# A change to a kernel

A Trainium2 kernel in raw Bass. Each change is traced through the code before it is run; then its result is given, and at the end why.

## The inputs

From the reference program:

~~~python
D_MODEL = 1024
BATCH = 1
SEQ = 512
DEPTH = 2
N_A_LAYERS = DEPTH // 2
N_B_LAYERS = DEPTH - N_A_LAYERS
LRU_WIDTH = D_MODEL
LRU_HEADS = 8
LRU_BLOCK = LRU_WIDTH // LRU_HEADS
CONV_WIDTH = 4
LRU_C = 8.0
HEAD_DIM = 64
N_HEADS = D_MODEL // HEAD_DIM
N_KV_GROUPS = 4
HEADS_PER_GROUP = N_HEADS // N_KV_GROUPS
CMP_BLOCK = 32
CMP_STRIDE = 16
CMP_HIDDEN = 256
SLC_BLOCK = 64
SLC_TOPK = 16
N_LOCAL_BLOCKS = 2
WINDOW = 512
Q_BLOCK = 128
ROPE_THETA = 10000.0
FFN_HIDDEN = ((8 * D_MODEL // 3 + 255) // 256) * 256
EPS = 1e-6
NEG = -1e30
FORCE = 1e30
GRID_W = 64
CTX_LEN = 256
ROPE_BASE = 10000.0
NEG_INF = -1e30
MLA_HEADS = 8
MLA_NOPE = 64
MLA_ROPE = 32
MLA_V = 64
MLA_Q_RANK = 256
MLA_KV_RANK = 128
MLA_IN = MLA_Q_RANK + MLA_KV_RANK + MLA_ROPE
NA_HEADS = 8
NA_KR_MAX = 8
NA_KC = 16
NA_CB = 16
NA_KB = 2 * NA_KC
SWA_HEADS = 16
SWA_KV_HEADS = 2
SWA_WINDOW = 128
SWA_BLOCK = 128
D_FF = (-(-8 * D_MODEL // 3) + 255) // 256 * 256
EVEN_IN = MLA_IN + 3 * NA_HEADS * HEAD_DIM
def setup_inputs(seed=0):
    out = dict(first_inputs(seed))
    for name, value in second_inputs(seed + 1).items():
        if name != "x":
            out[name + "_2"] = value
    return out
def setup_inputs(seed=0):
    import zlib
    import numpy as np
    out = dict(_drawn_inputs(seed))
    spreads = {}
    factors = {'a_norm': 4.243,
     'a_gate_b': 8.0,
     'kv_norm': 8.0,
     'k_norm': 8.0,
     'cmp_pos': 8.0,
     'cmp_b1': 26.198,
     'cmp_b2': 8.0,
     'b_norm': 8.0,
     'b_gate_b': 27.154,
     'q_norm': 8.0,
     'f_norm': 2.773,
     'mod_b_2': 3.047,
     'mla_q_norm_2': 8.0,
     'mla_kv_norm_2': 8.0,
     'mla_w_q_up_2': 2.728,
     'mla_w_uk_2': 2.822,
     'na_rel_bias_2': 64.0,
     'swa_sinks_2': 64.0,
     'odd_w_in_2': 7.365,
     'odd_w_out_2': 7.845}
    for name, (base, spread) in spreads.items():
        noise = np.random.default_rng([zlib.crc32(name.encode()), seed]).standard_normal(out[name].shape)
        drawn = base * np.exp(spread * noise) if base else spread * noise
        out[name] = jnp.asarray(drawn.astype(out[name].dtype))
    for name, factor in factors.items():
        out[name] = (out[name] * factor).astype(out[name].dtype)
    return out
~~~

## The kernel

This version passes the check below. Parts that the changes do not touch are left out, as marked.

~~~python
import numpy as np
import concourse.bass as bass
from concourse import mybir
from contextlib import ExitStack
F32 = mybir.dt.float32
F32R = mybir.dt.float32r
ALU = mybir.AluOpType
ACT = mybir.ActivationFunctionType
AX = mybir.AxisListType
NEG = -1e30
KB = 1024
def columns(widths):
# ... lines 13 to 19 left out
    ("causal", 128), ("band", 128), ("namask", 64), ("cos1", 512), ("sin1", 512),
    ("cosc", 32), ("sinc", 32), ("cmask", 128), ("valid", 1), ("eps", 1),
    ("cosm", 512), ("sinm", 512), ("coss", 512), ("sins", 512)])
VEC, VEC_N = columns([
# ... lines 24 to 30 stand in the diff
    def tensor_tensor(self, *a, **k):
        return lambda e: e.tensor_tensor(*a, **k)
    def scalar_tensor_tensor(self, *a, **k):
        return lambda e: e.scalar_tensor_tensor(*a, **k)
    def tensor_scalar(self, *a, **k):
        return lambda e: e.tensor_scalar(*a, **k)
# ... lines 37 to 44 left out
    def tensor_tensor_reduce(self, *a, **k):
        return lambda e: e.tensor_tensor_reduce(*a, **k)
# ... lines 47 to 50 left out
    def transpose(self, *a, **k):
        return lambda e: e.transpose(*a, **k)
# ... lines 53 to 55 left out
class Engine:
    def __init__(self, name, sem):
        self.name, self.sem, self.n, self.ops, self.seen = name, sem, 0, [], {}
    def wait(self, *tokens):
        for t in tokens:
            if t is None:
                continue
            if isinstance(t, list):
                self.wait(*t)
                continue
            sem, value = t
            if self.seen.get(id(sem), 0) < value:
                self.seen[id(sem)] = value
                self.ops.append(lambda e, sem=sem, value=value: e.wait_ge(sem, value))
    def do(self, fn, *after, inc=True):
        self.wait(*after)
        op = fn(LATER)
        if not inc:
            self.ops.append(op)
            return None
        self.n += 1
        self.ops.append(lambda e: op(e).then_inc(self.sem, 1))
        return (self.sem, self.n)
    def dma(self, dst, src, sem):
        self.ops.append(lambda e: e.dma_start(dst, src).then_inc(sem, 16))
# ... lines 81 to 87 left out
        self.ap, self.free, self.held = ap, [], False
class Ring:
    def __init__(self, aps):
        self.bufs, self.at = [Buffer(a) for a in aps], 0
    def take(self):
        for _ in self.bufs:
            b = self.bufs[self.at % len(self.bufs)]
            self.at += 1
            if not b.held:
                break
        assert not b.held
        b.held = True
        return b
def release(b, *tokens):
# ... lines 102 to 108 stand in the diff
        base = 16512
        top = [base]
        def at(name, off, shape, dt=F32):
            return nc.alloc_sbuf_tensor_at(name, shape, dt, offset=off)
        def new(name, shape, dt=F32):
            off = top[0]
            size = 4
            for s in shape[1:]:
                size *= s
            top[0] += (size + 31) // 32 * 32
            return at(name, off, shape, dt)
        Hh = new("H", [128, 8, 768])
        CON = new("CON", [128, CONST_N])
        VECS = new("VECS", [128, VEC_N])
        NR, NS, AHEAD = 4, 4, 3
        RAW = new("RAW", [128, NR, 1024])
        WH = new("WH", [128, NS, 1024], F32R)
        WL = new("WL", [128, NS, 1024], F32R)
        U0 = top[0]
        V0 = U0 + 48 * KB
# ... lines 129 to 136 stand in the diff
        assert top[0] <= 229344, top[0]
        UH, UL = at("UH", U0, [128, 8, 768], F32R), at("UL", U0 + 24 * KB, [128, 8, 768], F32R)
        UH5, UL5 = at("UH5", U0, [128, 8, 512], F32R), at("UL5", U0 + 16 * KB, [128, 8, 512], F32R)
        HH, HL = at("HH", V0, [128, 8, 768], F32R), at("HL", V0 + 24 * KB, [128, 8, 768], F32R)
        HH5, HL5 = at("HH5", V0, [128, 8, 512], F32R), at("HL5", V0 + 16 * KB, [128, 8, 512], F32R)
        TMP = at("TMP", T0, [128, 4, 768])
        ACC = at("ACC", T0 + 12 * KB, [128, 768])
        RS = at("RS", T0 + 15 * KB, [128, 768])
        PS = ctx.enter_context(nc.psum_tensor("PS", [128, 4096], F32))
        sems = {n: ctx.enter_context(nc.semaphore("s_" + n)) for n in ("pe", "dve", "act", "pool", "in", "vec", "out", "sh")}
        s_x = [ctx.enter_context(nc.semaphore(f"s_x{i}")) for i in range(8)]
        s_raw = [ctx.enter_context(nc.semaphore(f"s_raw{i}")) for i in range(NR)]
        s_rb = [ctx.enter_context(nc.semaphore(f"s_rb{i}")) for i in range(2)]
        pe, dve, act, pool = (Engine(n, sems[n]) for n in ("pe", "dve", "act", "pool"))
        sp = Engine("sp", None)
        lin = Ring([PS[:, 1024 * i:1024 * i + 1024] for i in range(3)])
        aux = Ring([PS[:, 3072 + 512 * i:3584 + 512 * i] for i in range(2)])
        tmps = Ring([TMP[:, i, :] for i in range(4)])
# ... lines 155 to 157 left out
        def vec(name, a=0, b=None):
            o, n = VEC[name]
            return VECS[:, o + a:o + (a + 1 if b is None else b)]
# ... lines 161 to 168 left out
        sp.dma(VECS[:, :], vecs, sems["vec"])
        TV = (sems["vec"], 16)
        for kt in range(8):
            sp.dma(Hh[:, kt, 0:512], xT[:, kt, :], s_x[kt])
        TIN = (sems["in"], 16)
# ... lines 174 to 176 left out
        def issue_dma():
# ... lines 178 to 189 left out
            sp.wait(raws[r].free)
            raw_n[r] += 16
            src = W[name][idx, :, 0:width]
            dst = RAW[:, r, 0:width]
# ... lines 194 to 197 left out
        def issue_split(j):
# ... lines 199 to 207 left out
            hi, lo, raw = WH[:, k, 0:w], WL[:, k, 0:w], RAW[:, s.r, 0:w]
            th = act.do(lambda e: e.activation(hi, raw, ACT.Copy), s.loaded, splits[k].free)
            tl = dve.do(lambda e: e.tensor_tensor(lo, raw, hi.bitcast(F32), ALU.subtract), s.loaded, th, splits[k].free)
# ... lines 211 to 213 left out
        def slab(name, idx, width=1024, split=True):
            j = state["use"]
            state["use"] += 1
            found.append((name, idx, width, split))
            if order is None:
                s = Slab()
                s.raw, s.hi, s.lo, s.loaded, s.ready = RAW[:, 0, :], WH[:, 0, :], WL[:, 0, :], None, []
                return s
            assert order[j] == (name, idx, width, split)
            while state["split"] < min(j + AHEAD + 1, len(order)):
                if order[state["split"]][3] and splits[state["nsplit"] % NS].held:
                    break
                while state["dma"] <= state["split"]:
                    before = state["dma"]
                    issue_dma()
                    if state["dma"] == before:
                        break
                if state["dma"] <= state["split"]:
                    break
                issue_split(state["split"])
                state["split"] += 1
            assert state["split"] > j
            return slabs[j]
        def done(s, token):
            if order is None:
                return
            if s.split:
                release(splits[s.k], token)
            else:
                release(raws[s.r], token)
                issue_dma()
        if order is not None:
# ... lines 246 to 252 stand in the diff
            mm(out, wh, xh, start, False)
            mm(out, wh, xl, False, False)
            return mm(out, wl, xh, False, stop, inc=inc)
        def linear(name, idx, K, X, ready, ranges):
            s = slab(name, idx, K * 128)
# ... lines 258 to 260 left out
            for kt in range(K):
                pe.wait(ready[kt])
                for a, b in ranges:
                    w = slice(kt * 128, kt * 128 + 128)
                    t = mm3(slot.ap[:, a:b], s.hi[:, w], s.lo[:, w], X[0](kt, a, b), X[1](kt, a, b),
                            kt == 0, kt == K - 1, inc=kt == K - 1 and b == ranges[-1][1])
            done(s, t)
            return slot, t
        def linear_many(tiles, K, X, ready, ranges):
# ... lines 270 to 280 left out
            for (s, slot), t in zip(ss, ts):
                done(s, t)
            return {tile: (slot, t) for tile, (_, slot), t in zip(tiles, ss, ts)}
        def by_tile(hi, lo):
            return (lambda kt, a, b: hi[:, kt, a:b]), (lambda kt, a, b: lo[:, kt, a:b])
        T512, T768 = [(0, 512)], [(0, 512), (512, 768)]
        def split_to(src, hi, lo, shift, *after):
            if shift is None:
                th = act.do(lambda e: e.activation(hi, src, ACT.Copy), *after)
                tl = dve.do(lambda e: e.tensor_tensor(lo, src, hi.bitcast(F32), ALU.subtract), th, *after)
            else:
                th = act.do(lambda e: e.activation(hi, src, ACT.Identity, bias=shift), *after)
                tl = dve.do(lambda e: e.scalar_tensor_tensor(lo, src, shift, hi.bitcast(F32), ALU.add, ALU.subtract), th, *after)
            return [th, tl]
        Ht = [[(s_x[kt], 16)] for kt in range(8)]
        class Norm:
            def __init__(self, N, free):
                self.N, self.n, self.t, self.free = N, 0, None, free
            def add(self, kt):
                N = self.N
                if self.n == 0:
                    self.t = act.do(lambda e: e.activation(ACC[:, 0:N], Hh[:, kt, 0:N], ACT.Square), Ht[kt], self.free)
                else:
                    b = tmps.take()
                    t = act.do(lambda e: e.activation(b.ap[:, 0:N], Hh[:, kt, 0:N], ACT.Square), Ht[kt], b.free)
                    if self.n == 7:
                        self.tail = (b, t)
                    else:
                        self.t = pool.do(lambda e: e.tensor_tensor(ACC[:, 0:N], ACC[:, 0:N], b.ap[:, 0:N], ALU.add), t, self.t)
                        release(b, self.t)
                self.n += 1
            def rstd(self):
                N = self.N
# ... lines 314 to 316 left out
                for a in range(0, N, 512):
                    mm(slot.ap[:, a:min(a + 512, N)], con("ones"), ACC[:, a:min(a + 512, N)], True, False)
                pe.wait(tb)
                for a in range(0, N, 512):
                    t = mm(slot.ap[:, a:min(a + 512, N)], con("ones"), b.ap[:, a:min(a + 512, N)], False, True, inc=True)
                release(b, t)
                self.read = t
                t = act.do(lambda e: e.activation(RS[:, 0:N], slot.ap[:, 0:N], ACT.Ln, bias=con("eps"), scale=1.0 / 1024), t, rs_free)
                release(slot, t)
                self.t = act.do(lambda e: e.activation(RS[:, 0:N], RS[:, 0:N], ACT.Exp, scale=-0.5), t)
                return self.t
        rs_free = []
        acc_free = []
        def logexp():
            act.do(lambda e: e.preload_act_table_set("natural_log_exp_and_others"), inc=False)
        def apply_norm(t, X, gain, shift, free, parts):
            ready = []
            for kt in range(8):
                toks = []
                b = tmps.take()
                for p, (a, z) in enumerate(parts):
                    td = dve.do(lambda e: e.scalar_tensor_tensor(b.ap[:, a:z], Hh[:, kt, a:z], gain(kt, p), RS[:, a:z],
                                                                 ALU.mult, ALU.mult), Ht[kt], t, b.free)
                    toks += split_to(b.ap[:, a:z], X[0](kt, a, z), X[1](kt, a, z), shift and shift(kt, p), td, free)
                release(b, *toks)
# ... lines 342 to 380 stand in the diff
        def residual(slot, t, m, parts, gate):
            toks = []
            for p, (a, z) in enumerate(parts):
                if gate is None:
                    toks.append(dve.do(lambda e: e.tensor_tensor(Hh[:, m, a:z], slot.ap[:, a:z], Hh[:, m, a:z], ALU.add), t, Ht[m]))
                else:
                    toks.append(dve.do(lambda e: e.scalar_tensor_tensor(Hh[:, m, a:z], slot.ap[:, a:z], gate(m, p), Hh[:, m, a:z],
                                                                        ALU.mult, ALU.add), t, Ht[m]))
            release(slot, *toks)
            Ht[m] = toks
        def ffn(layer_name, X, ready, parts, N, gate, step, norm):
            ranges = T768 if N == 768 else T512
            Hd = (HH, HL) if N == 768 else (HH5, HL5)
            j = 0
            hfree = []
            name = layer_name + "_in"
            first = linear_many([(name, 0), (name, 22), (name, 1)], 8, X, ready, ranges)
            def up(i):
                return first.pop((name, i)) if (name, i) in first else linear(name, i, 8, X, ready, ranges)
            for c, n in enumerate((8, 7, 7)):
                hid = []
                for i in range(n):
                    g, tg = up(j)
                    u, tu = up(22 + j)
                    b1, b2 = tmps.take(), tmps.take()
                    ta = act.do(lambda e: e.activation(b1.ap[:, 0:N], g.ap[:, 0:N], ACT.Silu), tg, b1.free)
                    release(g, ta)
                    tm = dve.do(lambda e: e.tensor_tensor(b2.ap[:, 0:N], b1.ap[:, 0:N], u.ap[:, 0:N], ALU.mult), ta, tu, b2.free)
                    release(u, tm)
                    release(b1, tm)
                    toks = split_to(b2.ap[:, 0:N], Hd[0][:, i, 0:N], Hd[1][:, i, 0:N], None, tm, hfree)
                    release(b2, *toks)
                    hid.append(toks)
                    step()
                    j += 1
                for m in range(8):
                    slot, t = linear(layer_name + "_out", c * 8 + m, n, by_tile(*Hd), hid, ranges)
                    residual(slot, t, m, parts, gate)
                    if c == 2 and norm is not None:
                        norm.add(m)
                    step()
                hfree = [pe.last()]
        parts5 = [(0, 512)]
        act.wait(TV)
        dve.wait(TV)
        N0 = Norm(512, None)
        for kt in range(8):
# ... lines 428 to 434 left out
        X5 = by_tile(UH5, UL5)
        ready = apply_norm(t, X5, lambda kt, p: vec("a_norm", kt), None, None, parts5)
# ... lines 437 to 452 left out
        t = dve.do(lambda e: e.tensor_scalar(s1, lam, -1.0, 0.0, ALU.mult, ALU.max), t)
        t = dve.do(lambda e: e.tensor_tensor(s4, s4, s1, ALU.add), t)
        NSPt = dve.do(lambda e: e.tensor_scalar(NSP, s4, -8.0, None, ALU.mult), t)
        masks_t = [act.do(lambda e: e.activation(IDR[:, :], con("ident"), ACT.Copy)),
                   act.do(lambda e: e.activation(CAUR[:, :], con("causal"), ACT.Copy))]
        xrt = []
        first = linear_many([("a_in", 8 + m) for m in range(3)], 8, X5, ready, T512)
        for m in range(8):
            slot, t = first[("a_in", 8 + m)] if m < 3 else linear("a_in", 8 + m, 8, X5, ready, T512)
            b = tmps.take()
            tz = dve.do(lambda e: e.memset(b.ap[:, 0:3], 0.0), b.free)
            tc = act.do(lambda e: e.activation(b.ap[:, 3:515], slot.ap[:, 0:512], ACT.Copy), t, b.free)
            release(slot, tc)
            o = XR[:, m, :]
            t = dve.do(lambda e: e.tensor_scalar(o, b.ap[:, 0:512], vec("conv_w", m), vec("conv_b", m), ALU.mult, ALU.add), tz, tc)
            for k in (1, 2, 3):
# ... lines 469 to 482 stand in the diff
        SG = at("SG", U0 + 32 * KB, [128, 8, 512])
        gt = [[], []]
        for k, dst in enumerate((RG, IG)):
            s = slab("gate_w", k, 1024, False)
            pe.wait(s.loaded)
            for m in range(8):
                slot = lin.take()
                t = mm(slot.ap[:, 0:512], s.raw[:, m * 128:m * 128 + 128], XR[:, m, :], True, True, slot.free, xrt[m], inc=True)
                ta = act.do(lambda e: e.activation(dst[:, m, :], slot.ap[:, 0:512], ACT.Sigmoid, bias=vec("gate_b", 8 * k + m)), t, ufree)
                release(slot, ta)
                gt[k].append(ta)
            done(s, t)
        act.do(lambda e: e.preload_act_table_set("exp_and_others"), inc=False)
        st = []
        for m in range(8):
            th = tmps.take()
# ... lines 499 to 502 left out
            t4 = dve.do(lambda e: e.scalar_tensor_tensor(SG[:, m, :], SG[:, m, :], 1.0, th.ap[:, 0:512], ALU.add, ALU.mult), t3)
            release(th, t4)
            t5 = pool.do(lambda e: e.tensor_tensor(IG[:, m, :], IG[:, m, :], XR[:, m, :], ALU.mult), gt[1][m], xrt[m])
# ... lines 506 to 510 left out
        for m in range(8):
            t2, t4, t5 = st[m]
            t = act.do(lambda e: e.activation(SG[:, m, :], SG[:, m, :], ACT.Sqrt, scale=-1.0), t4)
            t = dve.do(lambda e: e.tensor_tensor(SG[:, m, :], SG[:, m, :], IG[:, m, :], ALU.mult), t, t5)
            b = tmps.take()
            t = dve.do(lambda e: e.tensor_tensor_scan(b.ap[:, 0:512], RG[:, m, :], SG[:, m, :], 0.0, ALU.mult, ALU.add), t, t2, b.free)
            t = dve.do(lambda e: e.tensor_tensor(b.ap[:, 0:512], b.ap[:, 0:512], Y[:, m, :], ALU.mult), t, tY[m])
# ... lines 518 to 537 stand in the diff
        barrier()
        ready = apply_norm(t, X5, lambda kt, p: vec("kv_norm", kt), None, None, parts5)
        KH = [at("KHs", V0, [128, 4, 512], F32R), at("KHw", V0 + 16 * KB, [128, 4, 512], F32R)]
        KL = [at("KLs", V0 + 8 * KB, [128, 4, 512], F32R), at("KLw", V0 + 24 * KB, [128, 4, 512], F32R)]
        VT = at("VT", V0 + 32 * KB, [128, 4, 512])
        OST = at("OST", V0 + 40 * KB, [128, 1024])
# ... lines 544 to 565 left out
        def key_pair(x, t, g, kh, kl):
            toks = []
            for r, o, k in ((LO, HI, g), (HI, LO, g + 1)):
                th = act.do(lambda e: e.activation(kh(r, k), x[r, :], ACT.Copy), t)
                toks.append(act.do(lambda e: e.activation(kh(o, k), x[r, :], ACT.Copy), t))
                tl = dve.do(lambda e: e.tensor_tensor(kl(r, k), x[r, :], kh(r, k).bitcast(F32), ALU.subtract), t, th)
                toks.append(dve.do(lambda e: e.tensor_copy(kl(o, k), kl(r, k).bitcast(F32)), tl))
            return toks
        def query(x, t, r, q2, *free):
            o = HI if r == LO else LO
            th = act.do(lambda e: e.activation(q2(r), x(r), ACT.Copy), t, *free)
            tl = dve.do(lambda e: e.tensor_tensor(q2(o), x(r), q2(r).bitcast(F32), ALU.subtract), t, th, *free)
            return [th, tl]
        def head_norm_rope(slot, t, gain, out, use):
# ... lines 580 to 583 left out
            t2 = mm(ps.ap[:, 0:512], con("blk"), b.ap[:, 0:512], True, True, ps.free, t1, inc=True)
            t3 = act.do(lambda e: e.activation(b.ap[:, 0:512], ps.ap[:, 0:512], ACT.Ln, bias=con("eps"), scale=1.0 / 64), t2)
            release(ps, t3)
            t3 = act.do(lambda e: e.activation(b.ap[:, 0:512], b.ap[:, 0:512], ACT.Exp, scale=-0.5), t3)
            t4 = dve.do(lambda e: e.scalar_tensor_tensor(b.ap[:, 0:512], slot.ap[:, 0:512], gain, b.ap[:, 0:512], ALU.mult, ALU.mult), t3)
# ... lines 589 to 593 left out
        first = linear_many([("kv", 4), ("kv", 5), ("kv", 6)], 8, X5, ready, T512)
        def k_tiles():
            for br in range(2):
                for i in range(2):
                    m = 4 + 2 * br + i
# ... lines 599 to 605 stand in the diff
            KC = KCB[kv]
            for i in range(2):
                slot, t = linear("kv", 2 * kv + i, 8, X5, ready, T512)
                for h in range(2):
                    rows = slice(64 * h, 64 * h + 64)
                    g = 2 * i + h
# ... lines 612 to 618 stand in the diff
        pe.wait(s0.free, s1_.free, ready[7])
        for j in range(4):
            s = slab("kv_v", j)
            pe.wait(s.ready)
            for i in range(2):
                kt = 2 * j + i
                w = slice(512 * i, 512 * i + 512)
                for q in range(4):
                    tk = slice(128 * q, 128 * q + 128)
                    mm(accs[q], UH5[:, kt, tk], s.hi[:, w], kt == 0, False)
# ... lines 629 to 635 stand in the diff
        release(s1_, tb)
        vtt = tb
        readyb = apply_norm(rsT, X5, lambda kt, p: vec("b_norm", kt), None, [pe.last()], parts5)
        cmp_t = []
        for kv in range(2):
            KC = KCB[kv]
            hidt = []
            bias = []
            for mt in range(2):
                acc, ab = lin.take(), aux.take()
                pe.wait(acc.free, ab.free, kct[kv])
                for half in range(2):
                    s = slab("cmp_w1", kv * 4 + mt * 2 + half, 1024, False)
                    pe.wait(s.loaded)
                    for k8 in range(8):
                        k = half * 8 + k8
                        w = s.raw[:, k8 * 128:k8 * 128 + 128]
                        mm(acc.ap[:, 0:124].rearrange("p (g n) -> p g n", g=4), w, KC[:, :, 2 * k:2 * k + 16 * 30 + 1:16], k == 0, k == 15)
                        t = mm(ab.ap[:, 0:1], w, vec("cmp_pos", 16 * kv + k), k == 0, k == 15, inc=k8 == 7)
                    done(s, t)
                bb = SM[:, 48 + 2 * kv + mt:49 + 2 * kv + mt]
                tb = dve.do(lambda e: e.tensor_tensor(bb, ab.ap[:, 0:1], vec("cmp_b1", 2 * kv + mt), ALU.add), t)
                release(ab, tb)
# ... lines 659 to 665 stand in the diff
            pe.wait(s.loaded, ps.free, hidt)
            if kv == 0:
                for mt in range(2):
                    t = mm(ps.ap[LO, 0:124], s.raw[:, 64 * mt:64 * mt + 64], HID[:, mt, 0:124], mt == 0, mt == 1, inc=mt == 1)
                done(s, t)
                x, sq = tmps.take(), tmps.take()
                N = 124
                t = dve.do(lambda e: e.tensor_scalar(x.ap[LO, 0:N], ps.ap[LO, 0:N], vec("cmp_b2k")[LO, :], None, ALU.add), t, x.free)
                release(ps, t)
                t1 = act.do(lambda e: e.activation(sq.ap[LO, 0:N], x.ap[LO, 0:N], ACT.Square), t, sq.free)
                p2 = lin.take()
                t1 = mm(p2.ap[LO, 0:N], con("blk")[LO, 0:64], sq.ap[LO, 0:N], True, True, p2.free, t1, inc=True)
                logexp()
                t1 = act.do(lambda e: e.activation(sq.ap[LO, 0:N], p2.ap[LO, 0:N], ACT.Ln, bias=con("eps")[LO, :], scale=1.0 / 64), t1)
# ... lines 680 to 701 left out
            else:
# ... lines 703 to 709 left out
                for g in range(4):
                    for h in range(4):
                        vbt.append(dve.do(lambda e: e.tensor_tensor(VBD[32 * h:32 * h + 31, g, 64 * h:64 * h + 64],
                                                                    ps.ap[0:31, 64 * g:64 * g + 64], vec("cmp_b2v", 0, 64)[0:31, :], ALU.add), t, tz))
                release(ps, vbt[-1])
        ready = readyb
        acc_free = [norm.read]
        QG = SM[:, 56:57]
        dve.wait(kc_read)
        tq = dve.do(lambda e: e.tensor_scalar(QG, vec("q_norm"), 0.125, None, ALU.mult), TV)
        dve.wait(tq)
        logexp()
        qt = []
        def q_tiles():
# ... lines 724 to 730 stand in the diff
        t = act.do(lambda e: e.activation(b.ap[:, 0:512], slot.ap[:, 0:512], ACT.Sigmoid, bias=vec("gb")), t, b.free)
        release(slot, t)
        ps = aux.take()
# ... lines 734 to 736 left out
        tg = dve.do(lambda e: e.tensor_copy(GA[:, :, :], ps.ap.rearrange("p (q c) -> p q c", q=4)[:, :, 0:48]), tt, acc_free, norm.t)
# ... lines 738 to 750 left out
        def attention(rings, unit):
# ... lines 752 to 760 left out
            lo = unit.spans[0][0]
            for i, (a, z) in enumerate(unit.spans):
                te = act.do(lambda e: e.activation(b.ap[:, a - lo:z - lo], sl.ap[:, a:z], ACT.Exp, bias=st[:, i:i + 1],
                                                   accum_out=st[:, 4 + i:5 + i]), t, b.free)
# ... lines 765 to 769 left out
            for j, (col, v, oc, first, last) in enumerate(unit.blocks):
                tt = pe.do(lambda e: e.transpose(tp.ap[:, 128 * j:128 * j + 128], b.ap[:, col - lo:col - lo + 128], con("ident")),
                           inc=j in (3, nb - 1))
# ... lines 773 to 776 left out
            half = min(nb * 128, 512)
# ... lines 778 to 787 left out
            for j, (col, v, oc, first, last) in enumerate(unit.blocks):
                to = mm(o.ap[:, oc[0]:oc[1]], pt.ap[:, 128 * j:128 * j + 128], v, first, last, inc=j == nb - 1)
# ... lines 790 to 793 left out
        class Unit:
# ... lines 795 to 797 left out
            def scale(self, r, t):
                return t
        def rings(P, PT):
            return (Ring([b.ap for b in lin.bufs[0:2]]), Ring([lin.bufs[2].ap]), Ring(P), Ring(PT), Ring([b.ap for b in aux.bufs]))
# ... lines 802 to 809 stand in the diff
                    u = Unit()
                    st_c = stat()
                    def cmp_unit(q=q, g=g, st=st_c):
                        sl = RNG[0].take()
                        pe.wait(sl.free)
                        for h in range(4):
# ... lines 816 to 818 left out
                            t = mm(sl.ap[:, 32 * h:32 * h + 32], Q2[:, q, hd, :], KCL[:, g, :], False, True, inc=h == 3)
# ... lines 820 to 823 left out
                        t = dve.do(lambda e: e.tensor_tensor(bv, sv, con("cmask", 32 * q, 32 * q + 32).unsqueeze(1).to_broadcast([128, 4, 32]), ALU.add), t, b.free)
# ... lines 825 to 854 left out
                    for h0 in range(0, 4, per):
# ... lines 856 to 876 left out
                        def scale(r, t, q=q, hd=heads[0], per=per):
# ... lines 878 to 880 left out
                        def finish(o, r, t, q=q, g=g, places=places):
                            for n, (hd, br, c) in enumerate(places):
                                dst = OST[:, 64 * hd:64 * hd + 64]
# ... lines 884 to 890 left out
        def flush(q, nm, src, dst, t):
            toks = []
            for m0 in range(0, nm, 4):
# ... lines 894 to 896 left out
                hi, lo = dst(m0)
                sv = tp.ap[:, 0:512].rearrange("p (m n) -> p m n", m=4)
                if lo is None:
                    last = [act.do(lambda e: e.activation(hi, sv, ACT.Copy), tt)]
                else:
                    last = split_to(sv, hi, lo, None, tt)
# ... lines 903 to 906 left out
        qx = []
        for i in range(8):
            toks = []
# ... lines 910 to 916 stand in the diff
        pe.wait(masks_t)
        pipeline(nsa_units())
        OX = outputs_of(Q2)
        barrier()
        norm = Norm(512, None)
# ... lines 922 to 930 stand in the diff
        barrier()
# ... lines 932 to 948 stand in the diff
        KR = at("KR", V0 + 9 * KB, [128, 768])
        NQ = at("NQ", V0 + 12 * KB, [128, 4, 768])
        NK = at("NK", V0 + 24 * KB, [128, 4, 768])
        NV = at("NV", V0 + 36 * KB, [128, 6, 512])
        first = linear_many([("e_in", 4), ("e_in", 5), ("e_in", 6)], 8, X, ready, T768)
        for i in range(8):
            slot, t = first[("e_in", 4 + i)] if i < 3 else linear("e_in", 4 + i, 8, X, ready, T768)
            if i < 4:
                t = act.do(lambda e: e.activation(NQ[:, i, :], slot.ap[:, 0:768], ACT.Copy, scale=0.125), t)
# ... lines 958 to 961 left out
        pe.wait([s.free for s in ss])
# ... lines 963 to 1022 left out
        QRS = at("QRS", U0 + 42 * KB, [128, 2, 768], F32R)
        QLH, QLL = at("QLH", U0 + 12 * KB, [128, 2, 768], F32R), at("QLL", U0 + 18 * KB, [128, 2, 768], F32R)
        KRS, TH = at("KRS", V0 + 3 * KB, [128, 768], F32R), at("TH", T0 + 9 * KB, [128, 768], F32R)
        CKH, CKL = at("CKH", V0 + 6 * KB, [128, 768], F32R), at("CKL", V0 + 9 * KB, [128, 768], F32R)
        CT = at("CT", V0, [128, 6, 128])
        for half in range(2):
            s = slab("q_up", half, 768, False)
            pe.wait(s.loaded)
# ... lines 1031 to 1056 left out
        tk = dve.do(lambda e: e.tensor_tensor(KRS[HI, :], KR[HI, :], TH[HI, :].bitcast(F32), ALU.subtract), tb)
        tb = act.do(lambda e: e.activation(TH[:, :], CKV[:, :], ACT.Copy), tk)
        tl = dve.do(lambda e: e.tensor_tensor(CKL[:, :], CKV[:, :], TH[:, :].bitcast(F32), ALU.subtract), tb, tk, ta)
        th = act.do(lambda e: e.activation(CKH[:, :], TH[:, :].bitcast(F32), ACT.Copy), tl, ctt)
        uk = slab("mla_w", 0, 1024, False)
        pe.wait(uk.loaded, ctt, ta, tk, tl, th)
# ... lines 1063 to 1069 left out
        def mla_head(h):
# ... lines 1071 to 1082 left out
            th = act.do(lambda e: e.activation(QRS[blk(j), i, :], src, ACT.Copy), ql.free)
# ... lines 1084 to 1088 left out
        def mla_units():
            nxt = mla_head(0)
            for h in range(8):
                ql, tq = nxt
                for q in range(6):
# ... lines 1094 to 1112 left out
                    def finish(o, r, t, q=q, h=h):
                        dst = OS2[:, q, :]
                        t = dve.do(lambda e: e.tensor_scalar(dst, o[:, 0:128], r[:, 0:1], None, ALU.mult), t, ots2["free"])
# ... lines 1116 to 1139 left out
        NB = at("NB", U0 + 24 * KB, [128, 2, 14, 64])
        N2 = at("N2", V0, [128, 2, 768], F32R)
        NKH = at("NKH", V0 + 6 * KB, [128, 2, 768], F32R)
        NKL = [at("NKL0", U0 + 44 * KB, [128, 768], F32R), at("NKL1", T0 + 12 * KB, [128, 768], F32R)]
        RNG = rings([TMP[:, 0, :], TMP[:, 1, :], TMP[:, 3, :]], [TMP[:, 2, :], RS[:, :]])
        nh_free = [[], []]
        def na_head(h):
# ... lines 1147 to 1150 left out
            th = act.do(lambda e: e.activation(NKH[r, i, :], k, ACT.Copy), nh_free[i])
            toks.append(act.do(lambda e: e.activation(NKH[o, i, :], k, ACT.Copy), nh_free[i]))
            tl = dve.do(lambda e: e.tensor_tensor(NKL[i][r, :], k, NKH[r, i, :].bitcast(F32), ALU.subtract), th, nh_free[i])
# ... lines 1154 to 1158 left out
        def na_units():
            nxt = na_head(0)
            for h in range(8):
                i = h % 2
                tq = nxt
                sp.wait(nb_free[i])
                nbn[i] += 16
                sp.dma(NB[:, i, :, :], relb[h], s_rb[i])
                tb = pool.do(lambda e: e.tensor_tensor(NB[:, i, :, :], NB[:, i, :, :], con("namask").unsqueeze(1).to_broadcast([128, 14, 64]), ALU.add),
                             (s_rb[i], nbn[i]))
                for q in range(6):
# ... lines 1170 to 1182 left out
                    def maxes(ap, m, t, q=q, i=i, tb=tb):
# ... lines 1184 to 1187 left out
                        bias = NB[:, i, j:j + 8, :].rearrange("p r c -> p (r c)")
                        t1 = dve.do(lambda e: e.tensor_tensor_reduce(out=ap[:, 0:512], in0=ap[:, 0:512], in1=bias, scale=1.0, scalar=-3e38,
                                                                     op0=ALU.add, op1=ALU.max, accum_out=s8[:, 0:1]), t, tb)
                        nb_free[i] = [t1]
                        t2 = dve.do(lambda e: e.tensor_reduce(s8[:, 1:2], ap[:, 512:768], AX.X, ALU.max), t)
                        return dve.do(lambda e: e.tensor_scalar(m, s8[:, 0:1], s8[:, 1:2], -1.0, ALU.max, ALU.mult), t1, t2)
                    def finish(o, r, t, q=q, h=h):
                        return dve.do(lambda e: e.tensor_scalar(NBC[:, q, 64 * h:64 * h + 64], o[:, 0:64], r[:, 0:1], None, ALU.mult), t)
# ... lines 1196 to 1198 left out
                        nxt = na_head(h + 1)
        pipeline(na_units())
        t = dve.last()
# ... lines 1202 to 1211 stand in the diff
        for m in range(8):
            slot, t = linear("e_out", m, 8, by_tile(HH, HL), ready, T768)
            residual(slot, t, m, parts, gate(2, 0))
            norm.add(m)
        logexp()
        t = norm.rstd()
        acc_free = [norm.read]
        barrier()
        ready = apply_norm(t, X, lambda kt, p: mod(0, 4, kt, p), lambda kt, p: mod(0, 3, kt, p), None, parts)
        norm = Norm(768, acc_free)
        ffn("g0", X, ready, parts, 768, gate(5, 0), lambda: None, norm)
        logexp()
        t = norm.rstd()
        acc_free = [norm.read]
        barrier()
        ready = apply_norm(t, X, lambda kt, p: mod(1, 1, kt, p), lambda kt, p: mod(1, 0, kt, p), None, parts)
# ... lines 1228 to 1231 left out
        OST = at("OST2", V0 + 40 * KB, [128, 1024])
# ... lines 1233 to 1312 left out
        norm = Norm(512, None)
# ... lines 1314 to 1321 left out
        ready = apply_norm(t, X5, lambda kt, p: mod(1, 4, kt, p), lambda kt, p: mod(1, 3, kt, p), None, parts5)
        norm = Norm(512, acc_free)
# ... lines 1324 to 1327 left out
        for kt in range(8):
            b = Hh[:, kt, 0:512]
            td = dve.do(lambda e: e.scalar_tensor_tensor(b, b, vec("final", kt), RS[:, 0:512], ALU.mult, ALU.mult), t, Ht[kt])
            sp.wait(td)
            nout += 16
            sp.dma(outT[:, kt, :], b, sems["out"])
        sp.wait((sems["out"], nout))
# ... lines 1335 to 1344 left out
def build_consts():
    f = np.float32
    C = np.zeros((128, CONST_N), f)
    def put(name, a):
        o, n = CONST[name]
        C[:, o:o + n] = a
# ... lines 1351 to 1391 left out
    def axial(dim):
        half = dim // 2
# ... lines 1394 to 1396 left out
        rows, cols = tok // 64, tok % 64
# ... lines 1398 to 1405 left out
def kernel(**inputs):
# ... lines 1407 to 1410 left out
    I = {k: _np.asarray(v) for k, v in inputs.items()}
    f = _np.float32
    def km(w):
        K, M = w.shape
        return w.reshape(K // 128, 128, M // 128, 128).transpose(2, 1, 0, 3).reshape(M // 128, 128, K)
    def kn(w):
        return w.reshape(4, 2, 128, 512).transpose(0, 2, 1, 3).reshape(4, 128, 1024)
    def out_chunks(w):
# ... lines 1419 to 1421 left out
        for c, n in enumerate((8, 7, 7)):
            out[c, :, :, :n * 128] = a[k:k + n].transpose(2, 1, 0, 3).reshape(8, 128, n * 128)
            k += n
        return out.reshape(24, 128, 1024)
    W = {}
    W["a_in"], W["a_out"] = km(I["a_w_in"][0]), km(I["a_w_out"][0])
    W["gate_w"] = I["a_gate_w"][0].transpose(0, 2, 1, 3).reshape(2, 128, 1024)
    kv = I["kv_w"].reshape(1024, 6, 256)
    W["kv"] = km(_np.concatenate([kv[:, j] for j in (0, 1, 2, 4)], axis=1))
    W["kv_v"] = kn(_np.concatenate([kv[:, 3], kv[:, 5]], axis=1))
    w1 = I["cmp_w1"].reshape(2, 2, 8, 128, 2, 128)
    W["cmp_w1"] = w1.transpose(0, 4, 1, 3, 2, 5).reshape(8, 128, 1024)
    W["cmp_w2"] = I["cmp_w2"].reshape(2, 2, 128, 64).transpose(0, 2, 1, 3).reshape(2, 128, 128)
    W["b_in"] = km(_np.pad(I["b_w_in"][0], ((0, 0), (0, 80))))
    W["b_out"] = km(I["b_w_out"][0])
    for n, (a, b) in {"f": ("f_w_in", "f_w_out"), "g": ("ffn_w_gate_up_2", "ffn_w_down_2")}.items():
# ... lines 1438 to 1444 stand in the diff
    qu = I["mla_w_q_up_2"][0].reshape(256, 8, 96)
    qu = _np.concatenate([qu[:, :, :64].reshape(256, 512), qu[:, :, 64:].reshape(256, 256)], axis=1)
    W["q_up"] = qu.reshape(2, 128, 2, 3, 128).transpose(2, 1, 3, 0, 4).reshape(2, 128, 768)
    uk = I["mla_w_uk_2"][0].transpose(0, 2, 1).reshape(4, 128, 128).transpose(1, 0, 2).reshape(128, 512)
    uv = I["mla_w_uv_2"][0].transpose(1, 0, 2).reshape(128, 512)
    W["mla_w"] = _np.concatenate([uk, uv], axis=1)[None]
    W["e_out"] = km(I["even_w_out_2"][0])
    W["o_in"] = km(I["odd_w_in_2"][0])
    W["o_out"] = km(I["odd_w_out_2"][0])
    V = _np.zeros((128, VEC_N), f)
    def put(name, a):
        o, n = VEC[name]
        V[:, o:o + n] = a
    def cols(a):
        return a.reshape(-1, 128).T
    def twice(a):
        return _np.concatenate([a, a], axis=-1).reshape(-1, 128).T
    put("a_norm", cols(I["a_norm"]))
    put("conv_w", cols(I["a_conv_w"]))
    put("conv_b", cols(I["a_conv_b"]))
    put("gate_b", cols(I["a_gate_b"]))
    put("lam", cols(I["a_lambda"]))
    put("kv_norm", cols(I["kv_norm"]))
    put("k_norm", twice(I["k_norm"]))
    put("cmp_b1", cols(I["cmp_b1"]))
    put("cmp_b2k", twice(I["cmp_b2"][0]))
    put("cmp_b2v", _np.broadcast_to(I["cmp_b2"][1], (128, 64)))
    put("cmp_pos", cols(I["cmp_pos"]))
    put("b_norm", cols(I["b_norm"]))
    put("gb", _np.pad(I["b_gate_b"][0], (0, 80))[:, None])
    put("q_norm", twice(I["q_norm"]))
    put("f_norm", cols(I["f_norm"]))
    put("mod_b", cols(I["mod_b_2"]))
    put("mq_norm", cols(I["mla_q_norm_2"]))
# ... lines 1479 to 1491 stand in the diff
        a = _np.ascontiguousarray(a)
# ... lines 1493 to 1499 stand in the diff
    program(nc, Wd, *args, out, order)
    r = _run(nc, [arrays], core_ids=[0])
    return _np.ascontiguousarray(r.results[0]["out_0"].transpose(1, 0, 2).reshape(1024, 512).T)[None]
~~~

## The check

Each version is built for the chip and then run in the instruction-level simulator with its race detector on. The run must end, and the outputs must be finite and agree with the reference within bounds. A version can fail by a data race, a semaphore race, a deadlock, NaN or inf, wrong values, a read of memory that it has not written, or a refusal by the build. The simulator fills memory that was never written with NaN and refuses most reads of bytes that still belong to an earlier tile.

## Change 1, to the kernel above

~~~diff
--- before.py
+++ after.py
@@ -24,7 +24,7 @@
     ("a_norm", 8), ("conv_w", 32), ("conv_b", 8), ("gate_b", 16), ("lam", 8), ("kv_norm", 8),
     ("k_norm", 3), ("cmp_b1", 4), ("cmp_b2k", 1), ("cmp_b2v", 64), ("cmp_pos", 32), ("b_norm", 8),
     ("gb", 1), ("q_norm", 1), ("f_norm", 16), ("mod_b", 96), ("mq_norm", 2), ("mkv_norm", 1),
-    ("sinks", 16), ("final", 8), ("c", 16)])
+    ("sinks", 16), ("final", 8)])
 class Later:
     def activation(self, *a, **k):
         return lambda e: e.activation(*a, **k)
@@ -102,7 +102,7 @@
     b.free, b.held = list(tokens), False
 class Slab:
     pass
-def program(nc, W, consts, vecs, xT, ctxT, relb, outT, order):
+def program(nc, W, consts, vecs, xT, ctxT, relb, cond, outT, order):
     found = []
     ctx = ExitStack()
     with ctx:
@@ -129,8 +129,6 @@
         T0 = V0 + 48 * KB
         top[0] = T0 + 18 * KB
         MOD = new("MOD", [128, 96, 2])
-        CS = new("CS", [128, 8, 2])
-        CSS = new("CSS", [128, 8, 4], F32R)
         SM = new("SM", [128, 120])
         KCH, KCL = new("KCH", [128, 4, 32], F32R), new("KCL", [128, 4, 32], F32R)
         IDR, CAUR = new("IDR", [128, 128], F32R), new("CAUR", [128, 128], F32R)
@@ -246,7 +244,7 @@
             for _ in range(NR):
                 issue_dma()
         sp.dma(CON[:, :], consts, sems["in"])
-        sp.dma(Hh[:, :, 512:768], ctxT, sems["sh"])
+        sp.dma(Hh[:, :, 512:768], cond, sems["sh"])
         def mm(out, l, r, start, stop, *after, inc=False):
             return pe.do(lambda e: e.matmul(out, l, r, start=start, stop=stop), *after, inc=inc)
         def mm3(out, wh, wl, xh, xl, start, stop, inc=False):
@@ -342,39 +340,36 @@
                 ready.append(toks)
             rs_free[:] = [dve.last()]
             return ready
-        t = act.do(lambda e: e.activation(CS[:, :, :], vec("c", 0, 16).rearrange("p (k v) -> p k v", v=2), ACT.Silu), TV)
-        th = act.do(lambda e: e.activation(CSS[:, :, 0:2], CS[:, :, :], ACT.Copy), t)
-        tl = dve.do(lambda e: e.tensor_tensor(CSS[:, :, 2:4], CS[:, :, :], CSS[:, :, 0:2].bitcast(F32), ALU.subtract), t, th)
-        CSt = [t, th, tl]
+        CB = Hh[:, :, 512:768]
+        CSt = act.do(lambda e: e.activation(CB, CB, ACT.Silu), (sems["sh"], 16))
         mbt = []
         for j in (8, 32, 56, 80):
             mbt.append(dve.do(lambda e: e.tensor_scalar(vec("mod_b", j, j + 8), vec("mod_b", j, j + 8), 1.0, None, ALU.add), TV))
         mods = [0]
-        MODt = [None]
-        def mod_step(raw=False):
+        MODt = []
+        def mod_step():
             j = mods[0]
             if j >= 96:
                 return
             mods[0] += 1
-            s = slab("mod_w", j, 1024, not raw)
-            b = aux.take()
-            if raw:
-                pe.wait(s.loaded, b.free, CSt)
-                for kt in range(8):
-                    t = mm(b.ap[:, 0:2], s.raw[:, kt * 128:kt * 128 + 128], CS[:, kt, :], kt == 0, kt == 7, inc=kt == 7)
-                done(s, t)
-                MODt[0] = dve.do(lambda e: e.tensor_scalar(MOD[:, j, :], b.ap[:, 0:2], vec("mod_b", j), None, ALU.add), t, mbt)
-                release(b, MODt[0])
-                return
-            pe.wait(s.ready, b.free, CSt)
-            for kt in range(8):
-                w = slice(kt * 128, kt * 128 + 128)
-                mm(b.ap[:, 0:4], s.hi[:, w], CSS[:, kt, :], kt == 0, False)
-                t = mm(b.ap[:, 0:2], s.lo[:, w], CSS[:, kt, 0:2], False, kt == 7, inc=kt == 7)
+            s = slab("mod_w", j, 1024, False)
+            w = s.raw.rearrange("p (a n) -> p a n", a=4)
+            bias = vec("mod_b", j)
+            b = tmps.take()
+            junk = b.ap[:, 0:512].rearrange("p (a n) -> p a n", a=2)
+            half = MOD[:, j, 1:2]
+            t = dve.do(lambda e: e.tensor_tensor_reduce(out=junk, in0=w[:, 0:2, :], in1=CB[:, 0:2, :], scale=1.0, scalar=bias,
+                                                        op0=ALU.mult, op1=ALU.add, accum_out=half), s.loaded, CSt, mbt, b.free)
+            t = dve.do(lambda e: e.tensor_tensor_reduce(out=junk, in0=w[:, 2:4, :], in1=CB[:, 2:4, :], scale=1.0, scalar=half,
+                                                        op0=ALU.mult, op1=ALU.add, accum_out=MOD[:, j, 0:1]), t)
+            release(b, t)
+            t = dve.do(lambda e: e.tensor_tensor_reduce(out=w, in0=w, in1=CB[:, 4:8, :], scale=1.0, scalar=bias,
+                                                        op0=ALU.mult, op1=ALU.add, accum_out=half), t)
             done(s, t)
-            t = act.do(lambda e: e.activation(MOD[:, j, :], b.ap[:, 2:4], ACT.Identity, bias=vec("mod_b", j)), t, mbt)
-            MODt[0] = dve.do(lambda e: e.tensor_tensor(MOD[:, j, :], b.ap[:, 0:2], MOD[:, j, :], ALU.add), t)
-            release(b, MODt[0])
+            MODt[:] = [t]
+            if j == 95:
+                sp.wait(t)
+                sp.dma(CB, ctxT, sems["sh"])
         def mod(layer, part, kt, who):
             j = layer * 48 + part * 8 + kt
             return MOD[:, j, who:who + 1]
@@ -469,14 +464,12 @@
                 t = dve.do(lambda e, k=k: e.scalar_tensor_tensor(o, b.ap[:, k:k + 512], vec("conv_w", 8 * k + m), o, ALU.mult, ALU.add), t)
             release(b, t)
             xrt.append(t)
-            mod_step()
         tY = []
         for m in range(8):
             slot, t = linear("a_in", m, 8, X5, ready, T512)
             t = act.do(lambda e: e.activation(Y[:, m, :], slot.ap[:, 0:512], ACT.Gelu_apprx_tanh), t)
             release(slot, t)
             tY.append(t)
-            mod_step()
         ufree = [pe.last()]
         RG = at("RG", U0, [128, 8, 512])
         IG = at("IG", U0 + 16 * KB, [128, 8, 512])
@@ -518,20 +511,19 @@
             toks = split_to(b.ap[:, 0:512], YH[:, m, :], YL[:, m, :], None, t, xr_read)
             release(b, *toks)
             yrt.append(toks)
-            mod_step(True)
         norm = Norm(512, acc_free)
         for m in range(8):
             slot, t = linear("a_out", m, 8, by_tile(YH, YL), yrt, T512)
+            mod_step()
             residual(slot, t, m, parts5, None)
             norm.add(m)
-            mod_step()
         logexp()
         t = norm.rstd()
         acc_free = [norm.read]
         barrier()
         ready = apply_norm(t, X5, lambda kt, p: vec("f_norm", kt), None, None, parts5)
         norm = Norm(512, acc_free)
-        ffn("f0", X5, ready, parts5, 512, None, lambda: None, norm)
+        ffn("f0", X5, ready, parts5, 512, None, mod_step, norm)
         logexp()
         t = norm.rstd()
         rsT = t
@@ -599,7 +591,6 @@
                     slot, t = first[("kv", m)] if m < 7 else linear("kv", m, 8, X5, ready, T512)
                     yield head_norm_rope(slot, t, vec("k_norm", 1 + br), None,
                                          lambda x, t, br=br, i=i: key_pair(x, t, 2 * i, lambda r, k: KH[br][r, k, :], lambda r, k: KL[br][r, k, :]))
-                    mod_step()
         pipeline(k_tiles())
         kct = [[], []]
         for kv in range(2):
@@ -612,7 +603,6 @@
                     kct[kv].append(act.do(lambda e: e.activation(KC[LO, g, :], slot.ap[rows, 0:512], ACT.Copy), t))
                     kct[kv].append(act.do(lambda e: e.activation(KC[HI, g, 0:511], slot.ap[rows, 1:512], ACT.Copy), t))
                 release(slot, *kct[kv][-4:])
-                mod_step()
             kct[kv].append(dve.do(lambda e: e.memset(KC[HI, :, 511:512], 0.0)))
         s0, s1_ = lin.take(), lin.take()
         accs = [s0.ap[:, 0:512], s0.ap[:, 512:1024], s1_.ap[:, 0:512], s1_.ap[:, 512:1024]]
@@ -629,7 +619,6 @@
                     mm(accs[q], UH5[:, kt, tk], s.lo[:, w], False, False)
                     t = mm(accs[q], UL5[:, kt, tk], s.hi[:, w], False, kt == 7, inc=i == 1 and q == 3)
             done(s, t)
-            mod_step()
         ta = act.do(lambda e: e.activation(VT[:, 0:2, :], s0.ap.rearrange("p (a n) -> p a n", a=2), ACT.Copy), t)
         tb = act.do(lambda e: e.activation(VT[:, 2:4, :], s1_.ap.rearrange("p (a n) -> p a n", a=2), ACT.Copy), t)
         release(s0, ta)
@@ -659,7 +648,6 @@
                 th = act.do(lambda e: e.activation(HID[:, mt, 0:124], acc.ap[:, 0:124], ACT.Gelu_apprx_tanh, bias=bb), t, tb, cmp_t)
                 release(acc, th)
                 hidt.append(th)
-                mod_step()
             kc_read = [pe.last()]
             s = slab("cmp_w2", kv, 128, False)
             ps = lin.take()
@@ -724,7 +712,6 @@
             for i in range(8):
                 slot, t = linear("b_in", i, 8, X5, ready, T512)
                 yield head_norm_rope(slot, t, QG, QRAW[:, i, :], lambda x, t: qt.append(t) or [t])
-                mod_step()
         pipeline(q_tiles())
         slot, t = linear("b_in", 8, 8, X5, ready, T512)
         b = tmps.take()
@@ -802,8 +789,6 @@
         ost_free = []
         ost_t = {}
         otd = []
-        def transposed_out(qt_, cols, dst, n, free):
-            pass
         def nsa_units():
             for q in range(4):
                 for g in range(4):
@@ -910,7 +895,6 @@
             for j, r in enumerate((LO, HI)):
                 toks += query(lambda r: QRAW[r, i, :].rearrange("p (q n) -> p q n", q=4), None, r, lambda r: Q2[r, :, 2 * i + j, :])
             qx.append(toks)
-            mod_step()
         RNG = rings([PB[:, i, :] for i in range(3)], [PTB[:, 0, :], PTB[:, 1, :]])
         for b in RNG[2].bufs:
             b.free = [qx[7]]
@@ -922,9 +906,9 @@
         nothing = [[] for _ in range(8)]
         for m in range(8):
             slot, t = linear("b_out", m, 8, OX, nothing, T512)
+            mod_step()
             residual(slot, t, m, parts5, None)
             norm.add(m)
-            mod_step()
         logexp()
         t = norm.rstd()
         acc_free = [norm.read]
@@ -932,17 +916,17 @@
         ready = apply_norm(t, X5, lambda kt, p: vec("f_norm", 8 + kt), None, None, parts5)
         norm = Norm(768, acc_free)
         for kt in range(8):
-            Ht[kt] = [Ht[kt], (sems["sh"], 16)]
-        ffn("f1", X5, ready, parts5, 512, None, lambda: None, norm)
-        assert mods[0] >= 16
+            Ht[kt] = [Ht[kt], (sems["sh"], 32)]
+        ffn("f1", X5, ready, parts5, 512, None, mod_step, norm)
+        assert mods[0] == 96
         parts = [(0, 512), (512, 768)]
         X = by_tile(UH, UL)
         logexp()
         t = norm.rstd()
         acc_free = [norm.read]
         barrier()
-        act.wait(MODt[0])
-        dve.wait(MODt[0])
+        act.wait(MODt)
+        dve.wait(MODt)
         ready = apply_norm(t, X, lambda kt, p: mod(0, 1, kt, p), lambda kt, p: mod(0, 0, kt, p), None, parts)
         QC = at("QC", V0, [128, 2, 768])
         CKV = at("CKV", V0 + 6 * KB, [128, 768])
@@ -1202,10 +1186,6 @@
         for q in range(6):
             flush(q, 4, NBC[:, q, :], lambda m, q=q: (OT[:, 4 + m:8 + m, 128 * q:128 * q + 128], None), [t])
         barrier()
-        while mods[0] < 96:
-            mod_step()
-        act.wait(MODt[0])
-        dve.wait(MODt[0])
         ready = [split_to(OT[:, kt, :], HH[:, kt, :], HL[:, kt, :], None) for kt in range(8)]
         norm = Norm(768, None)
         gate = lambda part, l: (lambda m, p: mod(l, part, m, p))
@@ -1438,7 +1418,7 @@
         for l in range(2):
             W[f"{n}{l}_in"] = km(I[a][l])
             W[f"{n}{l}_out"] = out_chunks(I[b][l])
-    W["mod_w"] = _np.concatenate([km(I["mod_w_2"][0]), km(I["mod_w_2"][1])])
+    W["mod_w"] = I["mod_w_2"].transpose(0, 2, 1).reshape(96, 128, 1024)
     ew = I["even_w_in_2"][0]
     W["e_in"] = km(_np.concatenate([ew[:, 0:384]] + [ew[:, 384:416]] * 4 + [ew[:, 416:1440]], axis=1))
     W["e_v"] = kn(ew[:, 1440:1952])
@@ -1479,13 +1459,13 @@
     put("mkv_norm", cols(I["mla_kv_norm_2"]))
     put("sinks", _np.broadcast_to(I["swa_sinks_2"][0], (128, 16)))
     put("final", cols(I["final_norm_2"]))
-    put("c", _np.stack([cols(I["c_2"]), cols(I["c_ctx_2"])], axis=2).reshape(128, 16))
     rb = I["na_rel_bias_2"][0]
     dc = _np.clip(_np.arange(64)[None, :] - _np.arange(64)[:, None] + 15, 0, 30)
     g = rb[:, :, dc].transpose(0, 2, 1, 3)
     relb = _np.concatenate([g[:, :, 1:15], g[:, :, 0:14]], axis=1)
     xT = I["x"][0].T.reshape(8, 128, 512).transpose(1, 0, 2)
     cT = I["ctx_2"][0].T.reshape(8, 128, 256).transpose(1, 0, 2)
+    cond = _np.broadcast_to(_np.concatenate([I["c_2"].reshape(8, 128), I["c_ctx_2"].reshape(8, 128)]).reshape(8, 256), (128, 8, 256))
     nc = _bacc.Bacc("TRN2", target_bir_lowering=False, num_devices=1)
     arrays = {}
     def put_in(name, a):
@@ -1493,7 +1473,7 @@
         arrays["in_" + name] = a
         return nc.dram_tensor("in_" + name, a.shape, _mybir.dt.from_np(a.dtype), kind="ExternalInput").ap()
     Wd = {k: put_in(k, a) for k, a in W.items()}
-    args = [put_in("consts", build_consts()), put_in("vecs", V), put_in("xT", xT), put_in("ctxT", cT), put_in("relb", relb)]
+    args = [put_in("consts", build_consts()), put_in("vecs", V), put_in("xT", xT), put_in("ctxT", cT), put_in("relb", relb), put_in("cond", cond)]
     out = nc.dram_tensor("out_0", (128, 8, 512), _mybir.dt.float32, kind="ExternalOutput").ap()
     scratch = _bacc.Bacc("TRN2", target_bir_lowering=False, num_devices=1)
     order = program(scratch, Wd, *args, out, None)
~~~

### Trace

1. The hunks in the diff's order.
- VEC loses `("c", 16)`; `program` gains `cond`; `CS` and `CSS` go.
- The first `sems["sh"]` DMA into `Hh[:, :, 512:768]` now carries `cond`.
- `CB` names `Hh[:, :, 512:768]`, and Silu runs on it in place.
- `mod_step` becomes three DVE `tensor_tensor_reduce` instructions on a raw slab, with a `tmps` buffer for junk. At `j == 95` it queues `ctxT` into `CB` on `sh`.
- `mod_step` calls leave the a_in, scan, kv, cmp, b_in and Q2 loops and the late `while`. They stay in a_out and b_out, now before `residual`, and become `step` in both f layers.
- `Ht[kt]` now carries `(sems["sh"], 32)`, the assert is `mods[0] == 96`, and `MODt` is a list.
- The host side changes the `mod_w` layout and adds `cond`.

2. Layout. `cond` is the 1024 values of `c_2` followed by the 1024 of `c_ctx_2`, reshaped to (8, 256) and repeated on 128 partitions. Rows 0-3 are c and rows 4-7 are ctx. `mod_w_2.transpose(0, 2, 1).reshape(96, 128, 1024)` puts output column 128j+p on partition p, with K along the free axis. `w` is [128, 4, 256], so `w[:, 0:2, :]` meets c[0:512] and `w[:, 2:4, :]` meets c[512:1024]. The third instruction meets all of ctx. Tile 48*layer+8*part+kt agrees with `mod`. Shapes and values close.

3. The chain inside `mod_step`. `half` is MOD[:, j, 1]. The first reduce writes bias plus half of the dot product; the second starts from it and writes MOD[:, j, 0]; the third rewrites `half` with the ctx result. Each later one waits on `t`, so the same-engine read-after-write that the Trainium skill's VectorE page warns about is guarded by a semaphore. All operands are fp32 in SBUF starting at partition 0, so the two SBUF inputs share a quadrant. `scalar=bias` is a [128, 1] pointer where the other printed use passes the immediate -3e38. The Trainium skill's scalar-operand rules allow a [P, 1] operand read per partition; whether this builder method takes one is not printed.

4. Raw slab reuse. The third reduce writes its product over `w`, which is RAW. `done(s, t)` releases `raws[s.r]` with that token, and the next fill does `sp.wait(raws[r].free)`. The overwrite is ordered before the refill.

5. Could the raw ring stall `slab`? In the f layers the slab order is in0, in22, in1, mod, in23, mod, in2, in24, mod. At use of item 4 the splitter wants items up to 7, and item 3, a mod slab, holds its raw slot until `done`. That mod slab has been `done` by then. A blocked lookahead only breaks out of the loop, and the current item is present. This closes.

6. tmps. In `ffn`, b1 and b2 are released before `step()`. After `norm.add(7)` one buffer is held as the tail, leaving three of four for `mod_step`. In a_out and b_out the tail is taken after the last `mod_step`. This closes.

7. The first fill of `CB`. `cond` brings `sh` to 16, the ACT Silu waits `(sems["sh"], 16)`, and each mod reduce waits `CSt`. The norms in this stretch with N=512 read columns 0:512, and `residual` with `parts5` writes 0:512. `CB` is disjoint from those.

8. Counting `mod_step`. a_out gives 8, so j = 0..7. ffn f0 makes 22 calls after the up tiles and 3*8 after the down tiles, 46 in all, reaching 54. b_out gives 8, reaching 62. ffn f1 offers 46 more, so 96 is reached and `assert mods[0] == 96` holds.

9. Where j = 95 falls. It is the 96th call, the 34th of f1. Chunk c=0 uses 8 up + 8 down = 16 calls (j = 62..77). c=1 uses 7+8 = 15 (j = 78..92). In c=2 the third up tile is j = 95. Only there are `sp.wait(t)` and `sp.dma(CB, ctxT, sems["sh"])` queued, where `t` is the third reduce on DVE. `norm.add(m)` with N=768 starts later, at c == 2 m=0, so the fill is queued before those reads.

10. Who waits for `sh` at 32? Before the ffn stands `Ht[kt] = [Ht[kt], (sems["sh"], 32)]` for all eight tiles. The question is whether the first consumer of `Ht` in f1 is the c=2 norm. It is not: after the c=0 up tiles, `residual(slot, t, 0, parts, gate)` runs with gate None. It executes `dve.do(... ALU.add), t, Ht[m])`, and `Ht[0]` holds the nested pair. `Engine.wait` recurses into lists, so it reaches `(sh, 32)`.

11. Is that wait dropped as already seen? `dve.seen` for `sh` must be at least 32 to skip it. In the printed lines only ACT waited on `sh`, at 16, and no printed line waits on `sh` at 32 earlier. DVE therefore emits `wait_ge(sh, 32)` ahead of the first c=0 residual add.

12. Follow it. At this point f1 has emitted 8 mod steps, j = 62..69. For m=0 the order on DVE is the wait for sh ≥ 32, the residual add, then the reduces of j=70 and onward to j=95. `sh` stands at 16 after `cond`. The remaining 16 come from the `ctxT` DMA, which SP issues only after `sp.wait(t)` for j=95. That reduce sits behind the blocked wait on the same in-order DVE queue. DVE waits for SP's DMA and SP waits for DVE: a closed cycle, independent of timing.

13. Could another increment lift `sh` to 32? Its printed increments are the `cond` DMA (+16) and the `ctxT` DMA (+16). In the earlier form a single early DMA met `(sh, 16)` with no dependence on DVE, so the same `Ht` entry was harmless. Now it is not.

14. Remaining places. `act.wait(MODt)` before the norm that feeds `e_in` recurses into the list. The `put_in` argument order (relb, cond, out) matches the signature. SBUF use shrinks. No printed line shows an earlier race: the second `sh` DMA would come after every reader of `CB`.

15. Weighing. The pointer `scalar` is the only open build question, and it is small. The cycle of steps 10-12 is certain on every schedule once f1 reaches its first down tile. The forecast is that the run stops with DVE on `sh` ≥ 32 and SP on the DVE count of j=95.

Verdict before the run: it deadlocks (chance of passing: 3 in 100).

### Result

The version deadlocked.

~~~text
DeadlockException: Deadlock detected!
simulate(): machine quiescent with 42 timeline(s) still parked — deadlock:
  core 0 I-16345: parked on SemWait { wait: SyncWait { sync_type: semaphore, id: 101, ant_name: Some("s_dve"), wait_mode: sem_ge_imm, wait_value: Some(1150), wait_reg: None }, receive_overhead_ns: 29 }
  core 0 I-16362
~~~

## Trying a fix

Step 12 found this cycle. The cut message shows a wait for `s_dve` at 1150 without naming its engine; it is likely a wait behind DVE's blocked `(sems["sh"], 32)`. The repair must move that wait past j = 95, to `Norm.add`, the first reader of columns 512:768.

~~~diff
--- before.py
+++ after.py
@@ -297,4 +297,6 @@
             def add(self, kt):
                 N = self.N
+                if N == 768:
+                    act.wait((sems["sh"], 32))
                 if self.n == 0:
                     self.t = act.do(lambda e: e.activation(ACC[:, 0:N], Hh[:, kt, 0:N], ACT.Square), Ht[kt], self.free)
@@ -916,6 +918,4 @@
         ready = apply_norm(t, X5, lambda kt, p: vec("f_norm", 8 + kt), None, None, parts5)
         norm = Norm(768, acc_free)
-        for kt in range(8):
-            Ht[kt] = [Ht[kt], (sems["sh"], 32)]
         ffn("f1", X5, ready, parts5, 512, None, mod_step, norm)
         assert mods[0] == 96
~~~

The f1 residuals touch only 0:512 and no longer wait on `sh`. ACT waits for 32 in the first 768-wide `norm.add`, emitted after j = 95 and its DMA, so every wait looks back. DVE readers in `apply_norm` are ordered through `rstd`. The remaining risk is a fault the deadlock hid: the pointer `scalar` in the reduces, their values, or a left-out reader of the context columns. These look sound. Chance of passing: 85 in 100.

The patched version passed the check.

The passing run confirms that the cycle is gone; the patched version was not run on a chip. The patch cures the fault and gives up nothing of the change. The two hunks were run only together. "the first reader of columns 512:768" is false: the Silu and the mod reduces read `CB` earlier, and `Norm.add` is the first reader of the context data there. That the `s_dve` wait sits behind DVE's blocked one was marked likely.

## Why change 1 failed

A wait must not stand, on its own in-order queue, ahead of work that its increment needs. The rule follows from the code: `Engine.wait` places the wait where it is emitted, whichever columns the instruction touches. Before the change the same attachment asked for 16, met by an early DMA that depended on no DVE work. A chip would hang too (not run); the Trainium skill's page on debugging hangs lists unsatisfiable semaphore waits as a cause.

The trace in hindsight. The forecast of a deadlock was right, by the true cause. Steps 10 to 12 decided it and hold. Step 15 is wrong about where SP stops. The reduces of j = 70 stand behind DVE's blocked wait, and the refill of the raw slot that they release, with its `sp.wait(raws[r].free)`, is queued on SP long before `sp.wait(t)` of j = 95, so SP stops by that refill. The cycle is the same. The count in steps 8 and 9 also holds: 8 + 46 + 8 = 62 calls before f1, then chunks of 16 and 15, so j = 95 is the third up tile of c = 2. Step 3 left open whether the builder takes a pointer `scalar`; the failing version was built and simulated, and the patched version keeps that operand and passed, which settles it for this check. Steps 11 and 13 rested on printed lines only, with some DVE and semaphore lines left out.

To carry over. When a DMA is moved behind compute and its semaphore target raised, find on each engine the first instruction that carries that wait, whichever columns it touches, and check that the work feeding the DMA is not queued behind it, directly or through another engine's wait.
